# A change to a kernel

A Trainium2 kernel in raw Bass. Each change is traced through the code before it is run; then its result is given, and at the end why.

## The inputs

From the reference program:

~~~python
D_MODEL = 1024
BATCH = 1
SEQ = 512
DEPTH = 1
CTX_LEN = 256
GRID_W = 64
EPS = 1e-6
HEAD_DIM = 64
ROPE_THETA = 10000.0
ATT_HEADS = 8
ATT_KV_HEADS = 2
ATT_GROUP = ATT_HEADS // ATT_KV_HEADS
WINDOW = 128
ATT_BLOCK = 128
ATT_Q_W = ATT_HEADS * HEAD_DIM
ATT_KV_W = ATT_KV_HEADS * HEAD_DIM
SSM_HEADS = 8
SSM_HEAD_DIM = 64
SSM_INNER = SSM_HEADS * SSM_HEAD_DIM
SSM_GROUPS = 2
SSM_STATE = 64
SSM_CONV = 3
SSM_CHUNK = 128
SSM_BC_W = SSM_GROUPS * SSM_STATE
SSM_XBC_W = SSM_INNER + 2 * SSM_BC_W
DT_MIN = 0.001
DT_MAX = 0.1
FNET_GROUPS = 8
FNET_GROUP_DIM = 64
FNET_WIDTH = FNET_GROUPS * FNET_GROUP_DIM
SCONV_WIDTH = 512
SCONV_K = 3
N_BRANCHES = 4
BRANCH_W = 512
IN_SIZES = (ATT_Q_W, ATT_KV_W, ATT_KV_W, SSM_INNER, SSM_XBC_W, 2 * SSM_HEADS, FNET_WIDTH, 3 * SCONV_WIDTH)
IN_PROJ_W = sum(IN_SIZES)
N_EXPERTS = 32
N_EXPERT_GROUPS = 8
EXPERTS_PER_GROUP = N_EXPERTS // N_EXPERT_GROUPS
TOP_K = 2
D_EXPERT = 512
EXPERT_BLOCK = 128
~~~

The reference program's inputs, by name, type and shape:

~~~text
x: float32 [1, 512, 1024]
c: float32 [1, 1024]
ctx: float32 [1, 256, 1024]
c_ctx: float32 [1024]
norm1_w: float32 [1, 1024]
norm2_w: float32 [1, 1024]
w_ada: float32 [1, 1024, 6144]
b_ada: float32 [1, 6144]
w_in: float32 [1, 1024, 4112]
attn_sink: float32 [1, 8]
ssm_conv_w: float32 [1, 3, 768]
ssm_conv_b: float32 [1, 768]
ssm_dt_bias: float32 [1, 2, 8]
ssm_a_log: float32 [1, 2, 8]
ssm_d: float32 [1, 8]
ssm_norm_w: float32 [1, 512]
sconv_w: float32 [1, 3, 512]
w_gate: float32 [1, 1024, 4096]
b_gate: float32 [1, 4096]
w_branch: float32 [1, 4, 512, 1024]
w_o: float32 [1, 1024, 1024]
w_router: float32 [1024, 32]
router_bias: float32 [32]
moe_w1: float32 [1, 32, 1024, 512]
moe_w3: float32 [1, 32, 1024, 512]
moe_w2: float32 [1, 32, 512, 1024]
final_norm_w: float32 [1024]
~~~

## The kernel

This version passes the check below. Parts that the changes do not touch are left out, as marked.

~~~python
from contextlib import ExitStack
import numpy as np
import concourse.bass as bass
from concourse import mybir
F32 = mybir.dt.float32
FR = mybir.dt.float32r
I32 = mybir.dt.int32
U32 = mybir.dt.uint32
ALU = mybir.AluOpType
ACT = mybir.ActivationFunctionType
AX = mybir.AxisListType
P = 128
D, KD = 1024, 8
S, NCH = 512, 4
SC, NCC = 256, 2
EPS = 1e-6
NEG = -1.0e30
HD = 64
NE, NG, EPG = 32, 8, 4
BLK = 128
MAXU = 2 * S // BLK + NE - 1
SLOTS = 3
UNIT = 4096
TILE = 1024
RING, HI_RING = 5, 3
ROUNDS = MAXU // SLOTS
HALF = BLK // 2
NTAB = 2 * (MAXU + 3)
C_ID, C_LE, C_GE, C_LT, C_GT, C_ONE, C_PERM, C_BD, C_MASK = 0, 128, 256, 384, 512, 640, 768, 896, 1152
C_N = C_MASK + 7 * 128
Q_G1, Q_G2, Q_GF, Q_BADA, Q_BG, Q_CW, Q_CB, Q_SW, Q_SN, Q_C, Q_EPS, Q_EPS4, Q_ZERO, Q_IOTA, Q_DUMP, Q_DST = (
    0, 8, 16, 24, 72, 104, 122, 128, 140, 144, 160, 161, 162, 163, 164, 165)
Q_N = 173
R_DTB, R_ALOG, R_D, R_SINK, R_RB, R_IE, R_IG, R_IB, R_IH = 0, 16, 32, 40, 48, 80, 112, 120, 248
R_N = 376
MIX_ORDER = (3, 2, 0, 1)
def timeline():
# ... lines 38 to 40 left out
    def tile(*jobs):
        nonlocal t, macc
        t += [*jobs, ("macc", macc)]
        if macc > 4 and macc % 4 == 1:
            t += [("mod", macc // 4)]
        macc += 1
# ... lines 47 to 57 left out
        tile(("bg", m))
    for i in range(4):
        tile(("zk", i))
    t += [("macc", 31)] + [("z", c) for c in range(NCH)]
    t += [("xtr", c) for c in (4, 5, 0, 1, 2, 3)] + [("btr", 0), ("btr", 1), ("mod", 8)]
    att_step = 0
    def attention():
        nonlocal att_step
        h, att_step = att_step, att_step + 1
        return ([("S", h)] * (h < 32) + [("T", h - 2)] * (2 <= h < 34) + [("O", h - 3)] * (3 <= h < 35))
    t += [("V", 0), ("V", 1), ("F", 0)] + attention() + [("V", 2), ("F", 1)] + attention()
    t += [("V", 3), ("F", 2)] + attention() + [("F", 3)] + attention()
    ssm = [("st", d, k) for k in range(5) for d in range(2)]
    for c in range(NCH):
        for g in range(2):
            ssm += [("G", c, g), ("seg", c, g, 0), ("seg", c, g, 1), ("yoff", c, g), ("y", c, g)]
    ssm += [("ynorm",)] + [None] * 3 + [("ytr", c) for c in range(NCH)]
    point = 0
    def side():
        nonlocal point
        point += 1
        if point % 2 == 1 and att_step < 35:
            return attention()
        if ssm and (point % 2 == 0 or point % 4 == 3 or len(ssm) < 5):
            return [x for x in [ssm.pop(0)] if x]
        return []
# ... lines 84 to 93 left out
def tile_of(s):
    k = s[0]
    if k in ("xbc", "xbcc"):
        return "xbc", s[1]
    if k in ("k", "kc", "v", "vc"):
        return (k[0],)
    if k in ("fu", "q", "cg", "sx", "bg", "zk", "gate", "wo", "macc"):
        return s
    if k == "proj":
        return "branch", s[1], s[2] // 2
    return None
def is_split(x):
    return x[0] not in ("v", "macc", "branch")
def tile_order():
    steps, order, first, last = timeline(), [], {}, {}
# ... lines 109 to 125 left out
def bank_plan(steps):
    used, plan, rot = {}, {}, 0
# ... lines 128 to 132 left out
        elif k in ("gate", "proj", "O"):
            b = ("gate", "proj", "O").index(k)
        elif k in ("S", "srow"):
# ... lines 136 to 140 left out
        elif k in ("V", "T"):
            b = 5
        elif k in ("xtr", "btr", "F", "ytr"):
            b = 3 + s[1] % 2 * 4
        elif k in ("G", "y") and s[1] >= 2:
# ... lines 146 to 150 left out
        elif k in ("ssqc", "rtt"):
# ... lines 152 to 154 left out
        elif k in ("ynorm", "macc", "zk", "rtk"):
# ... lines 156 to 161 left out
            b = 7
        elif k == "cnt":
            b = 2
        elif k == "tab":
            b = 2
        else:
            b = 7
        used[b] = used.get(b, 0) + 1
        plan[s] = (b, used[b])
    return plan
def head(h):
    blk, g, j = h // 8, (h // 4) % 2, h % 4
    if blk == 0:
        return blk, g, j, [0, 1, 4, 5], 3 * P
    keys = [4, 5] + [c for c in (blk - 1, blk, blk + 1) if c < NCH]
    return blk, g, j, keys, 0
def hd_index(h):
    return h // 4 % 2 * 4 + h % 4
def chunk_cols(c):
    return c * P if c < NCH else S + 2 + (c - NCH) * P
class Tally:
    def __init__(self, eng):
        self.eng, self.count, self.last = eng, {}, None
    def __call__(self, sem, value=None):
        n = self.count.get(sem.name, 0) + 1 if value is None else value
        self.count[sem.name] = n
        self.last = (sem, n)
        return sem, 1
    def settle(self):
        if self.last:
            self.eng.wait_ge(*self.last)
            self.last = None
def build(nc, xT, ctxT, adaw, stream, consts, cossin, dft, cols, rows, wdt, wrt, wa, wb, w2, h2d, ybuf, outT):
    ctx = ExitStack()
    BASE = 16512
    def at(name, off, shape, dt=F32):
        return nc.alloc_sbuf_tensor_at(name, shape, dt, offset=BASE + off)
# ... lines 199 to 215 left out
    sq = at("sq", 49152, [P, 12, S])
    ropet = at("ropet", 65536, [P, 4, S])
    V = at("V", 65536, [P, 2, NCH * 256])
    E = at("E", 65536, [P, 2, S])
    Am = at("Am", 65536 + 4096, [P, 2, S])
    pads = at("pads", 73728, [P, 2, 772])
    acc = at("acc", 73728 + 6176, [P, 2, 772])
    th = at("th", 73728 + 12352, [P, 2, 772])
    sc = at("sc", 73728, [P, 3, 640])
    PT = at("PT", 73728 + 7680, [P, 640])
    gth = at("gth", 73728 + 10240, [P, S])
    xdd = at("xdd", 73728 + 12288, [P, S])
    ytmp = at("ytmp", 73728 + 14336, [P, 3, 256])
    amx = at("amx", 73728 + 17408, [P, 32, 8])
    xbcT = at("xbcT", 92288, [P, 6, 770])
    prevS = at("prevS", 92288, [P, 2, NCH, 256])
    tmpS = at("tmpS", 92288 + 8192, [P, 2, 256])
    Gm = at("Gm", 92288 + 10240, [P, 2, P])
    uT = at("uT", 110784, [P, NCH, S])
    attT = at("attT", 118976, [P, 4, S])
    qT = at("qT", 127168, [P, 4, S])
    dts = at("dts", 127168, [P, 8, 96])
    ssmT = at("ssmT", 127168, [P, 4, S])
    kT = at("kT", 135360, [P, S])
    kcT = at("kcT", 137408, [P, SC])
    vt = at("vt", 138432, [P, 6, P])
# ... lines 242 to 247 left out
    H = at("H", 177344, [P, KD, S])
    CT = at("CT", 193728, [P, C_N])
    o = 193728 + C_N * 4
    def up(n):
        return (n + 31) // 32 * 32
    QC = at("QC", o, [P, Q_N]); o += up(Q_N * 4)
    RW = at("RW", o, [P, R_N]); o += up(R_N * 4)
    WDT = at("WDT", o, [P, KD, 16]); o += up(512)
    rsx = at("rsx", o, [P, S]); macc = [at("macc0", o, [P, S]), at("macc1", 170176, [P, S])]; mtmp = at("mtmp", o, [P, S]); o += up(2048)
    rsc = at("rsc", o, [P, SC]); o += up(1024)
    mods = at("mods", o, [P, 48, 2]); o += up(384)
    A1 = at("A1", o, [P, KD, 2]); o += up(64)
    half = at("half", o, [P, 56]); o += up(224)
    sil = at("sil", o, [P, 16]); o += up(64)
    dtv = at("dtv", o, [P, 6, 16]); o += up(384)
    dta = at("dta", o, [P, 6, 16]); o += up(384)
    ea = at("ea", o, [P, 16]); o += up(64)
    dec = at("dec", o, [P, 6, 48]); o += up(1152)
    wdd = at("wdd", o, [P, 6, 16]); o += up(384)
    cds = at("cds", o, [P, 6, 2, 4]); o += up(192)
    sqw = at("sqw", o, [P, 1]); o += 32
    yst = at("yst", o, [P, 12]); o += up(64)
    assert o <= 229368 - BASE, o
    ering = at("ering", 0, [P, SLOTS, 3, UNIT])
    sqs = at("sqs", 32768, [P, KD, S])
    hA = at("hA", 81920, [P, KD, S])
    dg = at("dg", 73728, [P, KD, P])
    srow = at("srow", 77824, [P, D])
    h2t = at("h2t", 114688, [P, NCH, D])
    m0 = SLOTS * 3 * UNIT * 4
    WR = at("WR", m0, [P, KD, NE]); m0 += 1024
    swk = at("swk", m0, [P, KD, NE]); g16 = at("g16", m0, [P, 4, NCH, 16]); m0 += 1024
# ... lines 280 to 316 left out
    psum = ctx.enter_context(nc.psum_tensor("psum", [P, 8, 512], F32))
    def bk(b, n=1):
        return psum[:, b:b + n, :].rearrange("p b n -> p (b n)")
    steps = timeline()
    plan = bank_plan(steps)
    full = [ctx.enter_context(nc.semaphore(f"bank_full{i}")) for i in range(8)]
    empty = [ctx.enter_context(nc.semaphore(f"bank_read{i}")) for i in range(8)]
    def sem(name):
        return ctx.enter_context(nc.semaphore(name))
# ... lines 326 to 333 left out
    dve_c, act_c, pool_c = sem("dve_chain"), sem("act_chain"), sem("pool_chain")
# ... lines 335 to 339 left out
    smax_ready, exp_done, prob_ready = sem("smax_ready"), sem("exp_done"), sem("prob_ready")
# ... lines 341 to 369 left out
    def place(x):
        return ada_ring[:, raw_index[x] % 2, :] if x[0] == "macc" else ring[:, raw_index[x] % RING, :]
    def hi_place(x):
        return ring_hi[:, split_index[x] % HI_RING, :]
    def lo_place(x):
        return ring_lo[:, raw_index[x] % RING, :]
    def arrived(eng, x):
        n = 2 if x[0] == "macc" else RING
        i = raw_index[x]
        eng.wait_ge((ada_tile if x[0] == "macc" else tile_in)[i % n], 16 * (i // n + 1))
    def released(eng, x):
        s = last_use[x]
        if s[0] == "macc":
            eng.wait_ge(macc_ready, s[1] + 1)
        elif s[0] == "zk" and s[1] < 3:
            eng.wait_ge(zk_done, s[1] + 1)
        else:
            job_full(eng, ("z", 3) if s[0] == "zk" else s)
    def job_full(eng, s):
        b, n = plan[s]
        eng.wait_ge(full[b], n)
    def job_read(eng, s):
        b, n = plan[s]
        eng.wait_ge(empty[b], n)
    def claim(eng, s):
        b, n = plan[s]
        if n > 1:
            eng.wait_ge(empty[b], n - 1)
        return b
# ... lines 399 to 459 left out
        for h, last in enumerate((n, nh)):
# ... lines 461 to 470 left out
    def _(pe):
        def mm(out, lhsT, rhs, start, stop):
            return nc.tensor.matmul(out, lhsT, rhs, start=start, stop=stop)
        ID = CT[:, C_ID:C_ID + P]
        def three(out, w_hi, w_lo, h_hi, h_lo, start, stop):
            mm(out, w_hi, h_hi, start, False)
            mm(out, w_hi, h_lo, False, False)
            return mm(out, w_lo, h_hi, False, stop)
        def to_columns(u):
            job_read(pe, ("mr", u))
            if u == 0:
                pe.wait_ge(const_in, 16)
            for j in range(4):
                o = (4 * u + j) * 2
                ins = mm(bk(0)[:, o:o + 2], modrow[:, u, j * P:j * P + P], CT[0:2, C_ID:C_ID + 2], True, True)
            return ins
        def split_there(x):
            pe.wait_ge(hi_ready, split_index[x] + 1)
            pe.wait_ge(lo_ready, split_index[x] + 1)
        def project(s, cols, x, ctx_side):
            b = claim(pe, s)
            hi, lo = hi_place(x), lo_place(x)
            h_hi, h_lo = (hchi, hclo) if ctx_side else (Hhi, Hlo)
            for k in range(KD):
                ins = three(bk(b)[:, 0:cols], hi[:, k * P:k * P + P], lo[:, k * P:k * P + P], h_hi[:, k, :], h_lo[:, k, :],
                            k == 0, k == KD - 1)
            return ins.then_inc(full[b], 1)
        for s in steps:
# ... lines 499 to 580 left out
            elif k0 == "rot":
                b = claim(pe, s)
                job_read(pe, ("k",) if s[1] == 0 else ("q", s[1] - 1))
                mm(bk(b), CT[:, C_PERM:C_PERM + P], ropet[:, s[1] % 2, :], True, True).then_inc(full[b], 1)
            elif k0 == "dec":
                b = claim(pe, s)
# ... lines 587 to 637 left out
            elif k0 == "G":
# ... lines 639 to 641 left out
                mm(bk(b)[:, 0:P], xbcT[g * 64:g * 64 + 64, 4, o:o + P], xbcT[g * 64:g * 64 + 64, 5, o:o + P],
                   True, True).then_inc(full[b], 1)
            elif k0 == "seg":
                c, g, d = s[1:]
                b = claim(pe, s)
                pe.wait_ge(am_ready, 2 * (2 * c + g) + d + 1)
                m = C_GT if d == 0 else C_LT
                mm(bk(b), CT[:, m:m + P], Am[:, d, :], True, True).then_inc(full[b], 1)
            elif k0 == "yoff":
                c, g = s[1:]
# ... lines 652 to 667 left out
                ins.then_inc(full[b], 1)
            elif k0 == "ytr":
                b = claim(pe, s)
                c = s[1]
                pe.wait_ge(ynorm_done, c + 1)
                for m in range(4):
                    ins = nc.tensor.transpose(bk(b)[:, m * P:m * P + P], zs[:, c, m * P:m * P + P], ID)
                ins.then_inc(full[b], 1)
            elif k0 == "S":
                blk, g, j, keys, _ = head(s[1])
                b = claim(pe, s)
                if s[1] == 0:
                    pe.wait_ge(rope_ready, 5)
                    job_read(pe, ("kc",))
                rows_ = slice(g * 64, g * 64 + 64)
                for i, c in enumerate(keys):
                    rhs = kT[rows_, c * P:c * P + P] if c < NCH else kcT[rows_, (c - NCH) * P:(c - NCH) * P + P]
                    ins = mm(bk(b, 2)[:, i * P:i * P + P], qT[rows_, j, blk * P:blk * P + P], rhs, True, True)
                ins.then_inc(full[b], 1)
            elif k0 == "T":
                h = s[1]
                b = claim(pe, s)
                pe.wait_ge(prob_ready, h + 1)
                for i in range(len(head(h)[3])):
                    ins = nc.tensor.transpose(bk(b, 2)[:, i * P:i * P + P], sc[:, h % 3, i * P:i * P + P], ID)
                ins.then_inc(full[b], 1)
            elif k0 == "O":
                h = s[1]
                blk, g, j, keys, _ = head(h)
                b = claim(pe, s)
                job_read(pe, ("T", h))
                if h == 0:
                    job_read(pe, ("vc",))
                for i, c in enumerate(keys):
                    ins = mm(bk(b)[g * 64:g * 64 + 64, 0:P], vt[:, c, g * 64:g * 64 + 64], PT[:, i * P:i * P + P],
                             i == 0, i == len(keys) - 1)
                ins.then_inc(full[b], 1)
            elif k0 == "gate":
                split_there(s)
                project(s, S, s, False)
            elif k0 == "proj":
                n, d = s[1:]
                b = claim(pe, s)
                if d == 0:
                    job_read(pe, {3: ("bg", 3), 2: ("F", 3), 0: ("O", 31), 1: ("ytr", 3)}[n])
                if d % 2 == 0:
                    arrived(pe, tile_of(s))
                src = {3: scT, 2: uT, 0: attT, 1: ssmT}[n]
                for k in range(4):
                    o = k * 256 + d % 2 * P
                    ins = mm(bk(b), place(tile_of(s))[:, o:o + P], src[:, k, :], k == 0, k == 3)
                ins.then_inc(full[b], 1)
            elif k0 == "wo":
                d = s[1]
# ... lines 722 to 780 left out
            elif k0 == "bexp":
                b = claim(pe, s)
                pe.wait_ge(bex_ready, 1)
                mm(bk(b)[0:1, 0:P], bec[:, 0:1], ID, True, True).then_inc(full[b], 1)
            elif k0 == "tab":
                b = claim(pe, s)
# ... lines 787 to 790 left out
        XT, HB, AT, YB = [bk(0), bk(1)], [bk(2), bk(3)], [bk(4), bk(5)], [bk(6), bk(7)]
        def tokens_in(h, count):
            pe.wait_ge(xr_in[h], 16 * count)
            for q in range(4):
                ins = nc.tensor.transpose(XT[h][:, q * P:q * P + P], xr[h][:, q * P:q * P + P], ID)
            ins.then_inc(xt_full[h], 1)
        def up_and_gate(h, j, count, arrived_at):
            pe.wait_ge(xs_ready[h], count)
            for k in range(KD):
                if k % 4 == 0:
                    pe.wait_ge(w_in[j][k // 4], arrived_at)
                o = k % 4 * P + k // 4 * HALF
                for c in range(2):
                    w = (k % 4 * 2 + c) * S
                    ins = mm(HB[h][c * HALF:c * HALF + HALF, :], xs_[h][:, o:o + HALF], ering[:, j, k // 4, w:w + S],
                             k == 0, k == KD - 1)
            ins.then_inc(h_full[h], 1)
        def act_turn(h, count):
            pe.wait_ge(act_ready[h], count)
            for q in range(2):
                ins = nc.tensor.transpose(AT[h][:, q * P:q * P + P], sg[h][:, q * P:q * P + P], ID)
            ins.then_inc(at_full[h], 1)
# ... lines 813 to 866 left out
    def _(act):
        t = Tally(act)
        def A(out, in_, f, **kw):
            return nc.scalar.activation(out, in_, f, **kw)
# ... lines 871 to 879 left out
        def split_hi(i):
            x = split_tiles[i]
            arrived(act, x)
            if i >= HI_RING:
                released(act, split_tiles[i - HI_RING])
            A(hi_place(x), place(x), ACT.Copy).then_inc(*t(hi_ready))
            t.settle()
        for s in steps:
# ... lines 888 to 891 left out
            if k0 in ("ssq", "ssqc"):
                b, _n = plan[s]
                job_full(act, s)
                n, out = (S, rsx) if k0 == "ssq" else (SC, rsc)
                A(out[:, :], bk(b)[:, 0:n], ACT.Sqrt, scale=1.0 / D, bias=QC[:, Q_EPS:Q_EPS + 1]).then_inc(*t(empty[b], plan[s][1]))
            elif k0 == "mr":
                b, _n = plan[s]
                job_full(act, s)
                A(modrow[:, s[1], :], bk(b)[0:2, :], ACT.Copy).then_inc(*t(empty[b], plan[s][1]))
            elif k0 == "dtr":
                b, _n = plan[s]
                job_full(act, s)
                o, n = (0, S) if s[1] == 0 else (S, SC)
                A(dtrow[:, o:o + n], bk(b)[0:16, 0:n], ACT.Copy).then_inc(*t(empty[b], plan[s][1]))
            elif s == ("mod", 0):
                for w, dst in enumerate((Hx, hcx)):
                    for k in range(KD):
                        act.wait_ge(hm_ready, w * KD + k + 1)
                        A(dst[:, k, :], dst[:, k, :], ACT.Identity, bias=mods[:, k, w:w + 1]).then_inc(*t(h_ready))
                act.wait_ge(h_ready, 2 * KD)
                for k in range(KD):
                    A(Hhi[:, k, :], Hx[:, k, :], ACT.Copy).then_inc(*t(hhi_ready))
                split_hi(0)
                for k in range(NCH):
                    A(hchi[:, 2 * k:2 * k + 2, :], hcx[:, 2 * k:2 * k + 2, :], ACT.Copy).then_inc(*t(hhi_ready))
                split_hi(1)
            elif k0 in ("xbc", "xbcc"):
# ... lines 919 to 925 left out
                if k0 == "xbc":
                    A(pads[:, m % 2, 1:1 + S], bk(b), ACT.Copy).then_inc(*t(empty[b], plan[s][1]))
                else:
                    A(pads[:, m % 2, S + 3:S + 3 + SC], bk(b)[:, 0:SC], ACT.Copy).then_inc(*t(empty[b], plan[s][1]))
                    for mm_ in ([m - 1] if m else []) + ([m] if m == 5 else []):
                        act.wait_ge(conv_done, mm_ + 1)
# ... lines 932 to 934 left out
            elif k0 in ("k", "q"):
# ... lines 936 to 938 left out
                if i >= 2:
                    act.wait_ge(rope_ready, i - 1)
                A(ropet[:, i % 2, :], bk(b), ACT.Copy).then_inc(*t(empty[b], plan[s][1]))
            elif k0 in ("kc", "v", "vc", "fu"):
                b, _n = plan[s]
# ... lines 944 to 946 left out
                n = SC if k0 in ("kc", "vc") else S
                A(out, bk(b)[:, 0:n], ACT.Copy).then_inc(*t(empty[b], plan[s][1]))
            elif k0 == "dt":
                act.wait_ge(dt_abs, 1)
                A(dts[:, 2, :], dts[:, 1, :], ACT.Exp, scale=-1.0).then_inc(*t(dt_exp))
            elif k0 == "dec":
                b, _n = plan[s]
                job_full(act, s)
                A(dec[:, :, :].rearrange("p a n -> p (a n)"), bk(b)[:, 0:288], ACT.Exp).then_inc(*t(empty[b], plan[s][1]))
            elif k0 == "cg":
                m = s[1]
# ... lines 958 to 961 left out
                else:
                    job_read(act, ("sx", m - 1))
                A(th[:, 0, 0:S], bk(b), ACT.Copy).then_inc(*t(empty[b], plan[s][1]))
            elif k0 == "z":
                c = s[1]
# ... lines 967 to 973 left out
            elif k0 in ("xtr", "btr"):
                b, _n = plan[s]
                job_full(act, s)
                if k0 == "xtr":
                    A(xs[:, s[1], :], bk(b), ACT.Copy).then_inc(*t(empty[b], plan[s][1]))
                else:
                    A(btm[:, 3 * s[1]:3 * s[1] + 3, :].rearrange("p a n -> p (a n)"), bk(b)[:, 0:384],
                      ACT.Copy).then_inc(*t(empty[b], plan[s][1]))
            elif k0 == "V":
                ft = s[1]
                b, _n = plan[s]
                job_full(act, s)
                if ft == 0:
                    act.wait_ge(rope_ready, 5)
                if ft >= 2:
                    job_full(act, ("F", ft - 2))
                A(V[:, ft % 2, :], bk(b, 2), ACT.Copy).then_inc(*t(empty[b], plan[s][1]))
            elif k0 == "S":
                h = s[1]
                W = len(head(h)[3]) * P
                act.wait_ge(smax_ready, h + 1)
                A(sc[:, h % 3, 0:W], sc[:, h % 3, 0:W], ACT.Exp, bias=amx[:, h, 1:2],
                  accum_out=amx[:, h, 2:3]).then_inc(*t(exp_done))
                A(amx[:, h, 3:4], RW[:, R_SINK + hd_index(h):R_SINK + hd_index(h) + 1], ACT.Exp,
                  bias=amx[:, h, 1:2]).then_inc(*t(exp_done))
            elif k0 == "T":
                h = s[1]
                b, _n = plan[s]
                W = len(head(h)[3]) * P
                job_full(act, s)
                if h == 0:
                    job_read(act, ("z", 3))
                else:
                    job_full(act, ("O", h - 1))
                A(PT[:, 0:W], bk(b, 2)[:, 0:W], ACT.Copy).then_inc(*t(empty[b], plan[s][1]))
            elif k0 == "seg":
                c, g, d = s[1:]
                b, _n = plan[s]
                job_full(act, s)
                if 2 * c + g == 0:
                    job_full(act, ("F", 3))
                else:
                    job_full(act, ("y", (2 * c + g - 1) // 2, (2 * c + g - 1) % 2))
                A(E[:, d, :], bk(b), ACT.Exp).then_inc(*t(empty[b], plan[s][1]))
            elif k0 == "ynorm":
                act.wait_ge(y_done, 8)
                for c in range(NCH):
                    t.settle()
                    A(E[:, 0, :], zs[:, c, :], ACT.Square, accum_out=yst[:, c:c + 1]).then_inc(*t(ysq_done))
                act.wait_ge(ysq_done, NCH)
                A(yst[:, 4:8], yst[:, 0:4], ACT.Sqrt, scale=1.0 / S, bias=QC[:, Q_EPS4:Q_EPS4 + 1]).then_inc(*t(ystd))
            elif k0 == "gate":
                n, d = s[1:]
# ... lines 1027 to 1031 left out
                else:
                    job_read(act, ("z", 3))
                    act.wait_ge(half_ready, 1)
                A(gth[:, :], bk(b), ACT.Tanh, scale=0.5, bias=half[:, n * 8 + d:n * 8 + d + 1]).then_inc(*t(empty[b], plan[s][1]))
            elif k0 == "proj" and s[1] == MIX_ORDER[-1]:
                k = s[2]
                act.wait_ge(merge_done, 3 * KD + k + 1)
                A(mhi[:, k, :], merged[:, k, :], ACT.Copy).then_inc(*t(mhi_ready))
            elif k0 == "wo":
                d = s[1]
                job_read(act, s)
                A(sqs[:, d, :], H[:, d, :], ACT.Square).then_inc(*t(sq2_ready))
                A(hA[:, d, :], H[:, d, :], ACT.Copy, scale=A1[:, d, 1:2]).then_inc(*t(ha_ready))
            elif k0 == "srow":
                b, _n = plan[s]
                job_full(act, s)
                A(srow[:, :], bk(b, 2), ACT.Copy).then_inc(*t(empty[b], plan[s][1]))
            elif k0 == "ssq2":
                b, _n = plan[s]
                job_full(act, s)
                A(rst[:, 0, :], bk(b)[:, 0:8].rearrange("p (c t) -> p c t", t=2)[:, :, 0], ACT.Sqrt, scale=1.0 / D,
                  bias=QC[:, Q_EPS:Q_EPS + 1]).then_inc(*t(empty[b], plan[s][1]))
            elif k0 == "h2tr":
                b, _n = plan[s]
                job_full(act, s)
                act.wait_ge(rst_ready, 1)
                A(h2t[:, s[1], :], bk(b, 2), ACT.Copy, scale=rst[:, 1, s[1]:s[1] + 1]).then_inc(*t(empty[b], plan[s][1]))
            elif k0 == "rt":
                b, _n = plan[s]
                job_full(act, s)
                A(lgT[:, :], bk(b)[0:NE, :], ACT.Copy).then_inc(*t(empty[b], plan[s][1]))
            elif k0 == "rtt":
                act.wait_ge(lg_ready, 1)
                A(w32[:, :, :], lg[:, :, :], ACT.Exp, scale=-1.0).then_inc(*t(rexp))
        HB, AT, YB = [bk(2), bk(3)], [bk(4), bk(5)], [bk(6), bk(7)]
        def sigma(h, count):
            act.wait_ge(h_full[h], count)
            A(sg[h][:, :], HB[h][:, 0:S // 2], ACT.Sigmoid).then_inc(sig_ready[h], 1)
        def act_columns(h, count):
            act.wait_ge(at_full[h], count)
            A(at_[h][:, :], AT[h][:, 0:S // 2], ACT.Copy).then_inc(at_ready[h], 1)
        def rows_out(h, count, full_at):
            act.wait_ge(y_full[h], full_at)
            act.wait_ge(y_left[h], count)
            A(ysb[h][:, :], YB[h], ACT.Copy).then_inc(y_read[h], 1)
        for h in range(2):
            act.sem_inc(y_read[h], 1)
# ... lines 1079 to 1098 left out
        act.wait_ge(ssq3_full, 1)
        A(rs2[:, :], bk(2), ACT.Sqrt, scale=1.0 / D, bias=QC[:, Q_EPS:Q_EPS + 1]).then_inc(std3, 1)
    @block.vector
    def _(v):
        t = Tally(v)
        V_ = nc.vector
        def link(ins):
            ins.then_inc(*t(dve_c))
            t.settle()
        def TT(out, a, b, op):
            return V_.tensor_tensor(out, a, b, op)
# ... lines 1110 to 1115 left out
        def merge_lo(k):
            v.wait_ge(mhi_ready, k + 1)
            TT(mlo[:, k, :], merged[:, k, :], mhi[:, k, :].bitcast(F32), ALU.subtract).then_inc(*t(mlo_ready))
        def split_lo(i):
            x = split_tiles[i]
            v.wait_ge(hi_ready, i + 1)
            TT(lo_place(x), place(x), hi_place(x).bitcast(F32), ALU.subtract).then_inc(*t(lo_ready))
            t.settle()
        def conv(x, w, a, n):
            link(V_.scalar_tensor_tensor(a, x[:, 1:1 + n], w[1], a, ALU.mult, ALU.add))
            return V_.scalar_tensor_tensor(a, x[:, 2:2 + n], w[2], a, ALU.mult, ALU.add)
        def xbc_finish(m):
            v.wait_ge(tanh_done, m + 1)
            V_.scalar_tensor_tensor(xbcT[:, m, :], th[:, m % 2, 0:770], 1.0, acc[:, m % 2, 0:770], ALU.add,
                                    ALU.mult).then_inc(*t(xbc_ready))
        def norm_probs(h):
            W = len(head(h)[3]) * P
            v.wait_ge(exp_done, 2 * h + 2)
            link(TT(amx[:, h, 4:5], amx[:, h, 2:3], amx[:, h, 3:4], ALU.add))
            link(V_.reciprocal(amx[:, h, 5:6], amx[:, h, 4:5]))
            V_.tensor_scalar(sc[:, h % 3, 0:W], sc[:, h % 3, 0:W], amx[:, h, 5:6], None, ALU.mult).then_inc(*t(prob_ready))
        def hb(ap, n):
            return ap.unsqueeze(2).to_broadcast([P, ap.shape[1], n])
        for first, last in ((0, KD), (KD, KD + NCH)):
# ... lines 1140 to 1147 left out
        for s in steps:
# ... lines 1149 to 1224 left out
            elif k0 == "dt":
                job_full(v, s)
                T_ = [dts[:, i, :] for i in range(8)]
                x3 = dts[:, 0, :].rearrange("p (c n) -> p c n", n=16)
                TT(x3, bk(b)[:, 0:96].rearrange("p (c n) -> p c n", n=16),
                   RW[:, R_DTB:R_DTB + 16].unsqueeze(1).to_broadcast([P, 6, 16]), ALU.add).then_inc(*t(empty[b], plan[s][1]))
                job_read(v, s)
                V_.scalar_tensor_tensor(T_[1], T_[0], -1.0, T_[0], ALU.mult, ALU.max).then_inc(*t(dt_abs))
                v.wait_ge(dt_exp, 1)
                link(V_.tensor_scalar(T_[3], T_[2], 2.0, None, ALU.add))
# ... lines 1235 to 1255 left out
            elif k0 == "rot":
# ... lines 1257 to 1261 left out
                job_read(v, s)
                TT(kT[:, :] if i == 0 else qT[:, i - 1, :], ropet[:, 2, :], ropet[:, 3, :], ALU.add).then_inc(*t(rope_ready))
            elif k0 == "sx":
                m = s[1]
# ... lines 1266 to 1278 left out
                TT(scT[:, m, :], bk(b), acc[:, m % 2, 0:S], ALU.mult).then_inc(*t(empty[b], plan[s][1]))
            elif k0 == "z":
                c = s[1]
                v.wait_ge(z_tanh, c + 1)
                V_.scalar_tensor_tensor(zs[:, c, :], th[:, 0, 0:S], 1.0, bk(b), ALU.add, ALU.mult).then_inc(*t(empty[b], plan[s][1]))
            elif k0 == "F":
                job_full(v, s)
                V_.tensor_copy(uT[:, s[1], :], bk(b)).then_inc(*t(empty[b], plan[s][1]))
            elif k0 == "S":
                h = s[1]
                keys, mo = head(h)[3:]
                W = len(keys) * P
                job_full(v, s)
                if h >= 3:
                    job_full(v, ("T", h - 3))
                V_.scalar_tensor_tensor(sc[:, h % 3, 0:W], bk(b, 2)[:, 0:W], HD ** -0.5,
                                        CT[:, C_MASK + mo:C_MASK + mo + W], ALU.mult, ALU.add).then_inc(*t(empty[b], plan[s][1]))
                job_read(v, s)
                link(V_.tensor_reduce(amx[:, h, 0:1], sc[:, h % 3, 0:W], AX.X, ALU.max))
                V_.tensor_scalar(amx[:, h, 1:2], amx[:, h, 0:1], RW[:, R_SINK + hd_index(h):R_SINK + hd_index(h) + 1],
                                 -1.0, ALU.max, ALU.mult).then_inc(*t(smax_ready))
                if h >= 1:
                    norm_probs(h - 1)
            elif k0 == "T":
                if s[1] == 30:
                    norm_probs(31)
            elif k0 == "O":
                h = s[1]
                blk, g, j = head(h)[:3]
                r = slice(g * 64, g * 64 + 64)
                job_full(v, s)
                V_.tensor_copy(attT[r, j, blk * P:blk * P + P], bk(b)[r, 0:P]).then_inc(*t(empty[b], plan[s][1]))
            elif k0 == "st":
                d, k = s[1:]
                c = st_chunk[d][k]
                if s == ("st", 0, 0):
                    job_full(v, ("xtr", 3))
                    v.wait_ge(cds_ready, 4)
                dst = tmpS[:, d, :] if k == 0 else prevS[:, d, st_chunk[d][k + 1], :]
                job_full(v, s)
                if k == 0:
# ... lines 1320 to 1326 left out
            elif k0 == "G":
# ... lines 1328 to 1330 left out
                else:
                    TT(Gm[:, 0, :], bk(b)[:, 0:P], CT[:, C_LE:C_LE + P], ALU.mult).then_inc(*t(gm_ready))
                TT(Gm[:, 1, :], bk(b)[:, 0:P], CT[:, C_GE:C_GE + P], ALU.mult).then_inc(*t(empty[b], plan[s][1]))
            elif k0 == "seg":
                c, g, d = s[1:]
# ... lines 1336 to 1339 left out
            elif k0 == "yoff":
# ... lines 1341 to 1344 left out
                TT(y4, bk(b).rearrange("p (d h n) -> p d h n", d=2, h=4),
                   e4.unsqueeze(3).to_broadcast([P, 2, 4, HD]), ALU.mult).then_inc(*t(empty[b], plan[s][1]))
            elif k0 == "y":
                c, g = s[1:]
# ... lines 1349 to 1383 left out
            elif k0 == "wo":
# ... lines 1385 to 1394 left out
                for k in ([d - 1] if d > 1 else []) + ([d] if d == KD - 1 else []):
                    v.wait_ge(sq2_ready, k + 1)
                    ins = TT(sqs[:, 0, :], sqs[:, 0, :], sqs[:, k, :], ALU.add)
                    ins.then_inc(*t(sum2_ready if k == KD - 1 else dve_c))
                    t.settle()
            elif k0 == "rtt":
# ... lines 1401 to 1404 left out
                V_.tensor_scalar(lg[:, :, :].rearrange("p c n -> p (c n)"), lg[:, :, :].rearrange("p c n -> p (c n)"),
                                 -87.0, None, ALU.max).then_inc(*t(lg_ready))
                v.wait_ge(rexp, 1)
                link(V_.tensor_scalar(w32[:, :, :], w32[:, :, :], 1.0, None, ALU.add))
# ... lines 1409 to 1420 left out
                def first_max(out, x, iota, tmp, sm):
                    n = x.shape[2]
                    link(V_.tensor_reduce(sm, x, AX.X, ALU.max))
                    link(TT(tmp, x, sm.unsqueeze(2).to_broadcast([P, NCH, n]), ALU.is_equal))
                    link(V_.scalar_tensor_tensor(tmp, tmp, -1000.0, iota.unsqueeze(1).to_broadcast([P, NCH, n]),
                                                 ALU.mult, ALU.add))
                    link(V_.tensor_reduce(sm, tmp, AX.X, ALU.min))
                    link(TT(out, tmp, sm.unsqueeze(2).to_broadcast([P, NCH, n]), ALU.is_equal))
# ... lines 1429 to 1432 left out
                def flat(x):
                    return x.rearrange("p c g -> p (c g)").unsqueeze(2).to_broadcast([P, NCH * 8, 4])
# ... lines 1435 to 1447 left out
            elif k0 == "cnt":
                job_full(v, s)
                C = cnt
# ... lines 1451 to 1465 left out
                def each(x):
                    return x.unsqueeze(1).to_broadcast([P, NCH, NE])
# ... lines 1468 to 1495 left out
        XT, HB = [bk(0), bk(1)], [bk(2), bk(3)]
        def token_columns(h, count):
            v.wait_ge(xt_full[h], count)
            V_.tensor_copy(xs_[h][:, :], XT[h]).then_inc(xs_ready[h], 1)
        def silu_times(h, count):
            v.wait_ge(sig_ready[h], count)
            TT(sg[h][:, :], sg[h][:, :], HB[h][:, 0:S // 2], ALU.mult).then_inc(a1_done[h], 1)
            v.wait_ge(a1_done[h], count)
            TT(sg[h][:, :], sg[h][:, :], HB[h][:, S // 2:S], ALU.mult).then_inc(act_ready[h], 1)
# ... lines 1505 to 1537 left out
    def _(g_):
        t = Tally(g_)
        G_ = nc.gpsimd
        def hb(ap, n):
            return ap.unsqueeze(2).to_broadcast([P, ap.shape[1], n])
# ... lines 1543 to 1587 left out
        def gather(h, col, count):
            G_.tensor_copy(idx[:, h:h + 1], tabt[:, col]).then_inc(idx_ready[h], 1)
            g_.wait_ge(idx_ready[h], count)
            g_.sem_inc(idx_used, 1)
            G_.indirect_dma_start(out=xr[h][:, :], out_offset=None, in_=token_half,
                                  in_offset=bass.IndirectOffsetOnAxis(ap=idx[:, h:h + 1], axis=0),
                                  bounds_check=2 * S - 1, oob_is_err=False).then_inc(xr_in[h], 16)
        def scatter(h, col, count):
            G_.tensor_copy(idx[:, 2 + h:3 + h], tabd[:, col]).then_inc(idx_ready[2 + h], 1)
            g_.wait_ge(idx_ready[2 + h], count)
            g_.wait_ge(y_read[h], count + 1)
            g_.sem_inc(idx_used, 1)
            G_.indirect_dma_start(out=row_half, in_=ysb[h][:, :], in_offset=None,
                                  out_offset=bass.IndirectOffsetOnAxis(ap=idx[:, 2 + h:3 + h], axis=0),
                                  bounds_check=4 * S - 1, oob_is_err=False).then_inc(y_out[h], 16)
            g_.wait_ge(y_out[h], 16 * count)
            g_.sem_inc(y_left[h], 1)
# ... lines 1605 to 1659 left out
def kernel(**inputs):
# ... lines 1661 to 1665 left out
    def chan(x, n):
        return x.reshape(n, P, -1).transpose(1, 0, 2)
# ... lines 1668 to 1675 left out
    def units(w):
        n = w.shape[1] // S
        return w.reshape(KD, P, n, S).transpose(2, 1, 0, 3).reshape(n, P, UNIT)
# ... lines 1679 to 1694 left out
        elif kind in ("bg", "cg", "sx"):
# ... lines 1696 to 1700 left out
    def col(x):
        return x.reshape(-1, P).T
# ... lines 1703 to 1708 left out
        _np.zeros((P, 1), _np.float32), _np.arange(P, dtype=_np.float32)[:, None],
# ... lines 1710 to 1719 left out
    ins = {"xT": xT, "ctxT": ctxT, "adaw": ada[:4], "stream": stream, "consts": consts, "cossin": cossin, "dft": dft, "cols": cols,
           "rows": rows, "wdt": chan(dt, KD), "wrt": chan(a["w_router"], KD), "wa": w13[:, 0], "wb": w13[:, 1], "w2": w2}
    ins = {"in_" + k: _np.ascontiguousarray(v) for k, v in ins.items()}
    nc = _bacc.Bacc("TRN2", target_bir_lowering=False, num_devices=1)
    aps = {k[3:]: nc.dram_tensor(k, list(v.shape), _mybir.dt.from_np(v.dtype), kind="ExternalInput").ap()
           for k, v in ins.items()}
    aps["ybuf"] = nc.dram_tensor("expert_rows", [2 * S, D], _mybir.dt.float32, kind="Internal").ap()
    aps["h2d"] = nc.dram_tensor("token_rows", [S, D], _mybir.dt.float32, kind="Internal").ap()
    aps["outT"] = nc.dram_tensor("outT", [P, KD, S], _mybir.dt.float32, kind="ExternalOutput").ap()
# ... lines 1729 to 1733 left out
~~~

## The check

Each version is built for the chip and then run in the instruction-level simulator with its race detector on. The run must end, and the outputs must be finite and agree with the reference within bounds. A version can fail by a data race, a semaphore race, a deadlock, NaN or inf, wrong values, a read of memory that it has not written, or a refusal by the build. The simulator fills memory that was never written with NaN and refuses most reads of bytes that still belong to an earlier tile.

## Change 1, to the kernel above

~~~diff
--- before.py
+++ after.py
@@ -64,7 +64,8 @@
     def attention():
         nonlocal att_step
         h, att_step = att_step, att_step + 1
-        return ([("S", h)] * (h < 32) + [("T", h - 2)] * (2 <= h < 34) + [("O", h - 3)] * (3 <= h < 35))
+        even = h % 2 == 0
+        return ([("O", h // 2 - 2)] * (even and h >= 4) + [("T", h - 2)] * (2 <= h < 34) + [("S", h // 2)] * (even and h < 32))
     t += [("V", 0), ("V", 1), ("F", 0)] + attention() + [("V", 2), ("F", 1)] + attention()
     t += [("V", 3), ("F", 2)] + attention() + [("F", 3)] + attention()
     ssm = [("st", d, k) for k in range(5) for d in range(2)]
@@ -170,13 +171,13 @@
         plan[s] = (b, used[b])
     return plan
 def head(h):
-    blk, g, j = h // 8, (h // 4) % 2, h % 4
+    blk, g, j = h // 8, h % 2, h // 2 % 4
     if blk == 0:
         return blk, g, j, [0, 1, 4, 5], 3 * P
     keys = [4, 5] + [c for c in (blk - 1, blk, blk + 1) if c < NCH]
     return blk, g, j, keys, 0
 def hd_index(h):
-    return h // 4 % 2 * 4 + h % 4
+    return h % 2 * 4 + h // 2 % 4
 def chunk_cols(c):
     return c * P if c < NCH else S + 2 + (c - NCH) * P
 class Tally:
@@ -222,7 +223,6 @@
     acc = at("acc", 73728 + 6176, [P, 2, 772])
     th = at("th", 73728 + 12352, [P, 2, 772])
     sc = at("sc", 73728, [P, 3, 640])
-    PT = at("PT", 73728 + 7680, [P, 640])
     gth = at("gth", 73728 + 10240, [P, S])
     xdd = at("xdd", 73728 + 12288, [P, S])
     ytmp = at("ytmp", 73728 + 14336, [P, 3, 256])
@@ -254,7 +254,6 @@
     RW = at("RW", o, [P, R_N]); o += up(R_N * 4)
     WDT = at("WDT", o, [P, KD, 16]); o += up(512)
     rsx = at("rsx", o, [P, S]); macc = [at("macc0", o, [P, S]), at("macc1", 170176, [P, S])]; mtmp = at("mtmp", o, [P, S]); o += up(2048)
-    rsc = at("rsc", o, [P, SC]); o += up(1024)
     mods = at("mods", o, [P, 48, 2]); o += up(384)
     A1 = at("A1", o, [P, KD, 2]); o += up(64)
     half = at("half", o, [P, 56]); o += up(224)
@@ -267,6 +266,8 @@
     cds = at("cds", o, [P, 6, 2, 4]); o += up(192)
     sqw = at("sqw", o, [P, 1]); o += 32
     yst = at("yst", o, [P, 12]); o += up(64)
+    rsc = at("rsc", o, [P, SC])
+    PT = [at("PT0", 73728 + 7680, [P, 640]), at("PT1", o, [P, 640])]; o += 2560
     assert o <= 229368 - BASE, o
     ering = at("ering", 0, [P, SLOTS, 3, UNIT])
     sqs = at("sqs", 32768, [P, KD, S])
@@ -674,16 +675,19 @@
                     ins = nc.tensor.transpose(bk(b)[:, m * P:m * P + P], zs[:, c, m * P:m * P + P], ID)
                 ins.then_inc(full[b], 1)
             elif k0 == "S":
-                blk, g, j, keys, _ = head(s[1])
-                b = claim(pe, s)
-                if s[1] == 0:
+                p = s[1]
+                blk, _g, j, keys, _ = head(2 * p)
+                claim(pe, s)
+                if p == 0:
                     pe.wait_ge(rope_ready, 5)
                     job_read(pe, ("kc",))
-                rows_ = slice(g * 64, g * 64 + 64)
                 for i, c in enumerate(keys):
-                    rhs = kT[rows_, c * P:c * P + P] if c < NCH else kcT[rows_, (c - NCH) * P:(c - NCH) * P + P]
-                    ins = mm(bk(b, 2)[:, i * P:i * P + P], qT[rows_, j, blk * P:blk * P + P], rhs, True, True)
-                ins.then_inc(full[b], 1)
+                    for g in range(2):
+                        r = slice(g * 64, g * 64 + 64)
+                        rhs = kT[r, c * P:c * P + P] if c < NCH else kcT[r, (c - NCH) * P:(c - NCH) * P + P]
+                        out = bk(3 + g)[:, i * P:i * P + P] if i < 4 else bk(2)[:, P + g * P:2 * P + g * P]
+                        ins = mm(out, qT[r, j, blk * P:blk * P + P], rhs, True, True)
+                ins.then_inc(full[plan[s][0]], 1)
             elif k0 == "T":
                 h = s[1]
                 b = claim(pe, s)
@@ -692,15 +696,16 @@
                     ins = nc.tensor.transpose(bk(b, 2)[:, i * P:i * P + P], sc[:, h % 3, i * P:i * P + P], ID)
                 ins.then_inc(full[b], 1)
             elif k0 == "O":
-                h = s[1]
-                blk, g, j, keys, _ = head(h)
-                b = claim(pe, s)
-                job_read(pe, ("T", h))
-                if h == 0:
+                p = s[1]
+                keys = head(2 * p)[3]
+                b = claim(pe, s)
+                job_read(pe, ("T", 2 * p + 1))
+                if p == 0:
                     job_read(pe, ("vc",))
                 for i, c in enumerate(keys):
-                    ins = mm(bk(b)[g * 64:g * 64 + 64, 0:P], vt[:, c, g * 64:g * 64 + 64], PT[:, i * P:i * P + P],
-                             i == 0, i == len(keys) - 1)
+                    for g in range(2):
+                        ins = mm(bk(b)[g * 64:g * 64 + 64, 0:P], vt[:, c, g * 64:g * 64 + 64], PT[g][:, i * P:i * P + P],
+                                 i == 0, i == len(keys) - 1)
                 ins.then_inc(full[b], 1)
             elif k0 == "gate":
                 split_there(s)
@@ -709,7 +714,7 @@
                 n, d = s[1:]
                 b = claim(pe, s)
                 if d == 0:
-                    job_read(pe, {3: ("bg", 3), 2: ("F", 3), 0: ("O", 31), 1: ("ytr", 3)}[n])
+                    job_read(pe, {3: ("bg", 3), 2: ("F", 3), 0: ("O", 15), 1: ("ytr", 3)}[n])
                 if d % 2 == 0:
                     arrived(pe, tile_of(s))
                 src = {3: scT, 2: uT, 0: attT, 1: ssmT}[n]
@@ -989,23 +994,24 @@
                     job_full(act, ("F", ft - 2))
                 A(V[:, ft % 2, :], bk(b, 2), ACT.Copy).then_inc(*t(empty[b], plan[s][1]))
             elif k0 == "S":
-                h = s[1]
-                W = len(head(h)[3]) * P
-                act.wait_ge(smax_ready, h + 1)
-                A(sc[:, h % 3, 0:W], sc[:, h % 3, 0:W], ACT.Exp, bias=amx[:, h, 1:2],
-                  accum_out=amx[:, h, 2:3]).then_inc(*t(exp_done))
-                A(amx[:, h, 3:4], RW[:, R_SINK + hd_index(h):R_SINK + hd_index(h) + 1], ACT.Exp,
-                  bias=amx[:, h, 1:2]).then_inc(*t(exp_done))
+                for h in (2 * s[1], 2 * s[1] + 1):
+                    t.settle()
+                    W = len(head(h)[3]) * P
+                    act.wait_ge(smax_ready, h + 1)
+                    A(sc[:, h % 3, 0:W], sc[:, h % 3, 0:W], ACT.Exp, bias=amx[:, h, 1:2],
+                      accum_out=amx[:, h, 2:3]).then_inc(*t(exp_done))
+                    A(amx[:, h, 3:4], RW[:, R_SINK + hd_index(h):R_SINK + hd_index(h) + 1], ACT.Exp,
+                      bias=amx[:, h, 1:2]).then_inc(*t(exp_done))
             elif k0 == "T":
                 h = s[1]
                 b, _n = plan[s]
                 W = len(head(h)[3]) * P
                 job_full(act, s)
-                if h == 0:
+                if h < 2:
                     job_read(act, ("z", 3))
                 else:
-                    job_full(act, ("O", h - 1))
-                A(PT[:, 0:W], bk(b, 2)[:, 0:W], ACT.Copy).then_inc(*t(empty[b], plan[s][1]))
+                    job_full(act, ("O", h // 2 - 1))
+                A(PT[h % 2][:, 0:W], bk(b, 2)[:, 0:W], ACT.Copy).then_inc(*t(empty[b], plan[s][1]))
             elif k0 == "seg":
                 c, g, d = s[1:]
                 b, _n = plan[s]
@@ -1285,29 +1291,38 @@
                 job_full(v, s)
                 V_.tensor_copy(uT[:, s[1], :], bk(b)).then_inc(*t(empty[b], plan[s][1]))
             elif k0 == "S":
+                p = s[1]
+                keys, mo = head(2 * p)[3:]
+                W = len(keys) * P
+                job_full(v, s)
+                for g in range(2):
+                    h = 2 * p + g
+                    if h >= 3:
+                        job_full(v, ("T", h - 3))
+                    last = V_.scalar_tensor_tensor(sc[:, h % 3, 0:S], bk(3 + g), HD ** -0.5, CT[:, C_MASK + mo:C_MASK + mo + S],
+                                                   ALU.mult, ALU.add)
+                    if W > S:
+                        link(last)
+                        last = V_.scalar_tensor_tensor(sc[:, h % 3, S:W], bk(2)[:, P + g * P:2 * P + g * P], HD ** -0.5,
+                                                       CT[:, C_MASK + mo + S:C_MASK + mo + W], ALU.mult, ALU.add)
+                    if g == 0:
+                        link(last)
+                    else:
+                        last.then_inc(*t(empty[b], plan[s][1]))
+                        job_read(v, s)
+                    link(V_.tensor_reduce(amx[:, h, 0:1], sc[:, h % 3, 0:W], AX.X, ALU.max))
+                    V_.tensor_scalar(amx[:, h, 1:2], amx[:, h, 0:1], RW[:, R_SINK + hd_index(h):R_SINK + hd_index(h) + 1],
+                                     -1.0, ALU.max, ALU.mult).then_inc(*t(smax_ready))
+                    t.settle()
+            elif k0 == "T":
                 h = s[1]
-                keys, mo = head(h)[3:]
-                W = len(keys) * P
-                job_full(v, s)
-                if h >= 3:
-                    job_full(v, ("T", h - 3))
-                V_.scalar_tensor_tensor(sc[:, h % 3, 0:W], bk(b, 2)[:, 0:W], HD ** -0.5,
-                                        CT[:, C_MASK + mo:C_MASK + mo + W], ALU.mult, ALU.add).then_inc(*t(empty[b], plan[s][1]))
-                job_read(v, s)
-                link(V_.tensor_reduce(amx[:, h, 0:1], sc[:, h % 3, 0:W], AX.X, ALU.max))
-                V_.tensor_scalar(amx[:, h, 1:2], amx[:, h, 0:1], RW[:, R_SINK + hd_index(h):R_SINK + hd_index(h) + 1],
-                                 -1.0, ALU.max, ALU.mult).then_inc(*t(smax_ready))
-                if h >= 1:
-                    norm_probs(h - 1)
-            elif k0 == "T":
-                if s[1] == 30:
-                    norm_probs(31)
+                for q in ([0, 1] if h == 0 else [h + 1, h + 2] if h % 2 and h < 31 else []):
+                    norm_probs(q)
+                    t.settle()
             elif k0 == "O":
-                h = s[1]
-                blk, g, j = head(h)[:3]
-                r = slice(g * 64, g * 64 + 64)
-                job_full(v, s)
-                V_.tensor_copy(attT[r, j, blk * P:blk * P + P], bk(b)[r, 0:P]).then_inc(*t(empty[b], plan[s][1]))
+                blk, _g, j = head(2 * s[1])[:3]
+                job_full(v, s)
+                V_.tensor_copy(attT[:, j, blk * P:blk * P + P], bk(b)[:, 0:P]).then_inc(*t(empty[b], plan[s][1]))
             elif k0 == "st":
                 d, k = s[1:]
                 c = st_chunk[d][k]
~~~

### Trace

1. Hunks in order.
- `attention()`: order becomes O, T, S; S and O are issued per pair of heads (p = 0..15), on even h only.
- `head`/`hd_index`: g = h % 2, j = h // 2 % 4.
- SBUF: `PT` becomes a list of two; `rsc` moves to the address of `PT1`.
- PE S: writes banks 3, 4 and columns 128..383 of bank 2; one `full` increment.
- PE O: both halves into bank 2, columns 0..127, from `PT[g]`.
- PE proj: waits on `("O", 15)`.
- ACT S: loops over two heads. ACT T: `PT[h % 2]`, waits on `("O", h // 2 - 1)`.
- DVE S: pair loop. DVE T: `norm_probs`. DVE O: 128-partition copy.

2. Schedule. h=0: S(0). h=1: nothing. h=2: T(0), S(1). h=3: T(1). h=4: O(0), T(2), S(2). In general h=2p gives O(p-2), T(2p-2), S(p), and h=2p+1 gives T(2p-1). h=34 gives O(15); `att_step < 35` stops there. S covers 0..15, T 0..31 and O 0..15. The proj wait names an existing step.

3. Head mapping. `head(2 * p)` and `head(2 * p + 1)` share blk = p // 4 and j = p % 4, with g 0 and 1. `hd_index` gives g*4 + j, as before. For p=5: blk 1, j 1, sink indices 1 and 5. Correct.

4. Space, in bytes. 193728 + 8192 = 201920; QC 704 gives 202624; RW 1504 gives 204128; WDT 512 gives 204640; rsx 2048 gives 206688; mods 384 gives 207072; A1 64 gives 207136; half 224 gives 207360; sil 64 gives 207424; dtv and dta 768 give 208192; ea 64 gives 208256; dec 1152 gives 209408; wdd 384 gives 209792; cds 192 gives 209984; sqw 32 gives 210016; yst 64 gives 210080; PT1 2560 gives 212640. The limit is 229368 - 16512 = 212856. It fits by 216 bytes.

5. `rsc` against `PT1`. `rsc` is written at `ssqc`, before the context normalisation; `PT1` is first written by ACT at T(1), which needs scores, hence K and Q. The reader of `rsc` is in left-out lines, but `kc` depends on the normalised context and S(0) waits on `job_read(pe, ("kc",))`. `PT1` is written in full to W columns before O reads W columns. Closed.

6. Could the chain deadlock? DVE T(0) normalises 0 and 1 after `exp_done` reaches 4; ACT S(0) supplies 4 increments from `smax_ready` 1 and 2. PE T(0) then sees `prob_ready` 1. DVE T(1) normalises 2 and 3, needing S(1) on ACT, which lies before it. DVE T(29) normalises 30 and 31 after S(15), issued at h=30. ACT T(2p) waits on O(p-1), issued by PE just before T(2p). No cycle.

7. `sc` slots. S(p) writes slots 2p % 3 and (2p+1) % 3. For head 2p+1 the wait is `job_full(v, ("T", h - 3))`, that is T(2p-2), which PE issues before S(p). Head 2p-1 stays in the third slot. Closed. The two `PT` buffers are guarded by the waits in step 6.

8. Score widths. Blocks 0 and 3 have 4 keys; blocks 1 and 2 (p = 4..11) have 5. For i = 4 the output is `bk(2)[:, P + g * P:2 * P + g * P]`: columns 128..255 and 256..383. DVE reads the same columns, with mask columns S..640. Values agree. The operand has one PSUM input and is legal.

9. O accumulates two groups interleaved in bank 2, on partitions 0..63 and 64..127. The Trainium skill's page on PSUM says groups in different quadrants of one bank are independent, so the `start` of g=1 does not clear g=0. Closed.

10. Bank 2 is also O's bank: `b = ("gate", "proj", "O").index(k)` gives 2. S claims only its planned bank; its rule is in left-out lines of `bank_plan`, and the former `bk(b, 2)` fits 3. Is O's next write ordered after DVE's read of S's tail? O(p-1) waits on `job_read(pe, ("T", 2 * p + 1))` with its own index, that is T(2p-1). ACT reaches T(2p-1) after S(p), where it waits on `smax_ready` 2p+2, which follows both DVE tail reads. Ordered.

11. The other direction, at p = 4, h = 8. PE issues O(2) into bank 2, T(6), then S(4), whose fifth key writes bank 2. DVE must copy O(2) out of bank 2: `V_.tensor_copy(attT[:, j, ...], bk(b)[:, 0:P])`, incrementing `empty[2]`. Does S(4) wait for that? T(6) waits on `prob_ready` 7, given by DVE at step T(5), before O(2); and on `empty[5]` from ACT's T(5), which waits only on `full` of O(1). S(4) waits on the previous user of its own bank, which precedes O(2) in the DVE's order if that bank is 3. The first wait on O(2)'s read is O(3)'s claim at h = 10. Nothing orders the DVE read and the PE write.

12. Do disjoint columns rescue it? The skill's PSUM page says collisions go by bank and 32-partition quadrant, disjoint columns included, and asks for a semaphore by bank. S writes all 128 partitions and the DVE reads all 128. It repeats for p = 4..11. The distance is T(6)'s four transposes plus eight score matmuls, so an actual overlap needs the DVE to lag; the missing order does not.

13. Row tiles. At i = 4, g = 0 uses partitions 0..63 and g = 1 uses 64..127 as contraction rows, consecutive matmuls into bank 2, same quadrants. The TensorE and PSUM pages' account of tiling lets different row tiles run concurrently but not into the same bank. For i < 4 `bk(3 + g)` separates them; the tail does not. A second conflict of the same kind.

14. Weighing. Slots, sums, counts and space hold; no hang or wrong value follows on paper. The first fault met is bank 2 at p = 4: the tail's two row tiles and the unclaimed write beside O(2)'s read. Whether a detector counts disjoint columns of one bank is the remaining doubt. The forecast is a PSUM bank conflict, reported as a data race.

Verdict before the run: it fails with a data race (chance of passing: 36 in 100).

### Result

The version failed with a data race.

~~~text
PsumBankConflict: PSUM bank conflict (core 0): PE WRITE(psum) and the earlier DVE READ(psum) both use PSUM bank 2, partitions 0-31, and nothing orders them: the earlier instruction is DVE instruction #308 and engine PE is only synchronized with DVE instructions through #301.
Prior Instruction I-6670 : DVE TensorCopy wait:S[bank_full2]>=17 out=[dt.float32@attT_87_set+1024:[[2048, 128], [1, 128]]] in=[dt.float32@psum_set+1024:[[4096, 128], [1, 128]]]  update:S[bank_read2]++1
Current Instruction I-2209 :  PE Matmult out=[dt.float32@psum_set+1152:[[4096, 128], [1, 128]]] in=[dt.float32@kT_91_set+256:[[512, 64], [1, 128]], dt.float32@qT_88_set+128:[[2048, 64], [1, 128]]] start_tensor_calc=True stop_tensor_calc=True tile_size=(64, 128) tile_position=(0, 0) 
~~~

## Trying a fix

Steps 11 and 12 found the named fault: the DVE TensorCopy waiting for `bank_full2` 17 reads O(2) out of bank 2, and S(4)'s tail Matmult writes offset 1152 there, while PE knows DVE only through #301, not #308. The repair needs O(p - 2)'s read before the tail. Step 13's two row tiles in that bank also need a completion wait between them.

~~~diff
--- before.py
+++ after.py
@@ -340,4 +340,5 @@
     z_tanh, sc_ready = sem("z_tanh"), sem("sc_ready")
     smax_ready, exp_done, prob_ready = sem("smax_ready"), sem("exp_done"), sem("prob_ready")
+    tail_written = sem("tail_written")
     xdd_ready, am_ready, xd_ready = map(sem, "xdd_ready am_ready xd_ready".split())
     m_ready, gm_ready, y_done, ysq_done, ystd, ynorm_done = map(sem, "m_ready gm_ready y_done ysq_done ystd ynorm_done".split())
@@ -683,9 +684,15 @@
                     job_read(pe, ("kc",))
                 for i, c in enumerate(keys):
+                    if i == 4:
+                        job_read(pe, ("O", p - 2))
                     for g in range(2):
                         r = slice(g * 64, g * 64 + 64)
                         rhs = kT[r, c * P:c * P + P] if c < NCH else kcT[r, (c - NCH) * P:(c - NCH) * P + P]
                         out = bk(3 + g)[:, i * P:i * P + P] if i < 4 else bk(2)[:, P + g * P:2 * P + g * P]
+                        if i == 4 and g == 1:
+                            pe.wait_ge(tail_written, p - 3)
                         ins = mm(out, qT[r, j, blk * P:blk * P + P], rhs, True, True)
+                        if i == 4 and g == 0:
+                            ins.then_inc(tail_written, 1)
                 ins.then_inc(full[plan[s][0]], 1)
             elif k0 == "T":
~~~

DVE reaches O(p - 2) before S(p), and its PE job is already issued, so the new wait orders the copy without a cycle. Tails occur for p = 4..11, so `tail_written` counts 1..8, matching `p - 3`, and separates the row tiles. SBUF is unchanged; one semaphore is added. The remaining risk is a left-out job planned on bank 2 between S(p) and O(p - 1), or a hidden fault at the moved `rsc`. A pass is more likely than not. Chance of passing: 77 in 100.

The patched version passed the check.

The run confirms that the two waits together clear the check; it tests neither alone, and the patched version was not run on a chip. The patch cures the fault, with the printed tail layout and pairing intact. It gives up overlap: the PE's tail waits for the copy of `O(p - 2)`, and the second row tile waits for the first. The forecast's risk of another job on bank 2 concerned left-out lines; this run reports no conflict there.

## Why change 1 failed

The deciding rule, from the Trainium skill's page on PSUM, is that two engines are kept apart by bank and 32-partition quadrant, disjoint columns included. Before the change, S wrote only from its own claimed bank on through `bk(b, 2)`, with one head's row tile per step; O's writes to its bank went through `claim(pe, s)`. A chip would be harmed whenever the two accesses overlap: the PSUM page measures wrong reads there.

The trace in hindsight. Steps 11 and 12 decided it, by the pair of accesses and by the bank rule. Step 11 has one false phrase: T(5) "waits only on `full` of O(1)"; the code also has `job_full(act, s)`, its own bank's count, which does not change the finding. Step 11 also rested on left-out `bank_plan` lines for S's bank; the message settles that no earlier wait covers the copy. The result settles step 14's doubt: disjoint columns of one bank do count. Step 13's row-tile conflict was not reported; the patched version puts a completion wait between the two tail matmuls. Whether that conflict alone would be caught was not run.

To carry over. When a change lets a job write into a bank other than the one it claims, check that a wait, direct or through a chain, puts its access after every earlier read or write by another engine in the same quadrants of that bank, and that later ones come after it, even where the columns are disjoint. Two matmuls of different row tiles of one tiling mode into one such bank and quadrant need a completion wait or an explicit drain between them as well.
